# A change to a kernel

A Trainium2 kernel in raw Bass. Each change is traced through the code before it is run; then its result is given, and at the end why.

## The inputs

From the reference program:

~~~python
D_MODEL = 1024
BATCH = 1
SEQ = 512
DEPTH = 2
GRID_W = 64
CTX_LEN = 256
N_MIXERS = 2
N_MLA_LAYERS = (DEPTH + 1) // 2
N_GDN_LAYERS = DEPTH // 2
DEEPNORM_ALPHA = (2.0 * DEPTH) ** 0.25
DEEPNORM_BETA = (8.0 * DEPTH) ** -0.25
N_MOD = 6
LN_EPS = 1e-5
RMS_EPS = 1e-6
MLA_HEADS = D_MODEL // 128
MLA_Q_RANK = D_MODEL // 2
MLA_KV_RANK = D_MODEL // 4
MLA_NOPE = 128
MLA_ROPE = 64
MLA_V = 128
MLA_IN_W = MLA_Q_RANK + MLA_KV_RANK + MLA_ROPE
MLA_SCALE = (MLA_NOPE + MLA_ROPE) ** -0.5
Q_BLOCK = 128
ROPE_THETA = 10000.0
GDN_K_HEADS = D_MODEL // 128
GDN_V_HEADS = 2 * GDN_K_HEADS
GDN_DK = 128
GDN_DV = 128
GDN_KW = GDN_K_HEADS * GDN_DK
GDN_VW = GDN_V_HEADS * GDN_DV
GDN_QKV_W = 2 * GDN_KW + GDN_VW
GDN_IN_W = GDN_QKV_W + GDN_VW + 4 * GDN_V_HEADS
GDN_CONV = 5
CHUNK = 64
D_FF = int(math.ceil(8 * D_MODEL / 3 / 256)) * 256
N_MIXERS_2 = 3
EXPAND = 2
E_WIDTH = EXPAND * D_MODEL
HEAD_DIM = 128
N_Q_HEADS = E_WIDTH // HEAD_DIM
N_KV_HEADS = max(1, N_Q_HEADS // 4)
def setup_inputs(seed=0):
    out = dict(first_inputs(seed))
    for name, value in second_inputs(seed + 1).items():
        if name != "x":
            out[name + "_2"] = value
    return out
def setup_inputs(seed=0):
    import zlib
    import numpy as np
    out = dict(_drawn_inputs(seed))
    spreads = {}
    factors = {'ctx': 3.332,
     'b_mod': 6.288,
     'ln1_b': 4.061,
     'ln2_b': 3.774,
     'mla_q_norm': 8.0,
     'mla_kv_norm': 8.0,
     'gdn_norm': 8.0,
     'ctx_2': 8.0,
     'c_ctx_2': 5.061,
     'ada_b_2': 8.0,
     'attn_w_in_2': 2.947,
     'attn_sink_2': 8.0,
     's5_w_in_2': 4.284,
     's5_lam_re_2': 64.0,
     's5_lam_im_2': 64.0,
     's5_log_step_2': 64.0,
     's5_b_re_2': 64.0,
     's5_b_im_2': 64.0,
     's5_c_re_2': 64.0,
     's5_c_im_2': 64.0,
     's5_d_2': 4.739,
     's5_glu_w_2': 8.0,
     's5_glu_b_2': 64.0}
    for name, (base, spread) in spreads.items():
        noise = np.random.default_rng([zlib.crc32(name.encode()), seed]).standard_normal(out[name].shape)
        drawn = base * np.exp(spread * noise) if base else spread * noise
        out[name] = jnp.asarray(drawn.astype(out[name].dtype))
    for name, factor in factors.items():
        out[name] = (out[name] * factor).astype(out[name].dtype)
    return out
~~~

## The kernel

This version passes the check below. Parts that the changes do not touch are left out, as marked.

~~~python
import numpy as np
import concourse.bass as bass
from concourse import mybir
F32 = mybir.dt.float32
ACT = mybir.ActivationFunctionType
ALU = mybir.AluOpType
AX = mybir.AxisListType
D = 1024
LAT, CTX = 512, 256
T = LAT + CTX
KD = D // 128
GRID_W = 64
ALPHA = 4.0 ** 0.25
FF = 2816
KF = FF // 128
# ... lines 16 to 19 left out
BOTH = ((0, 512), (512, 768))
LATS = ((0, 512),)
LEVELS = 7
def pairs(eng, groups, body):
    for g in range(min(2, groups)):
        body(g, g, True)
    if groups > 3:
        with eng.Fori(1, groups // 2) as p:
            for s in range(2):
                body(p * 2 + s, s, False)
    if groups > 2 and groups % 2:
        body(groups - 1, 0, False)
def one(g):
    return bass.ds(g, 1)
def rows_of(dram, g):
    return dram[one(g), :, :].rearrange("o p n -> (o p) n")
# ... lines 36 to 42 left out
class Core:
    def __init__(self, nc, ins):
        self.nc, self.ins = nc, ins
# ... lines 46 to 50 left out
        self.tmp = f("tmp", 2, 2, T)
        self.mod = f("mod", 144, 4)
        self.vec = f("vec", ins["vecs"].shape[1])
        self.ones = f("ones", 128)
        self.ident = f("ident", 128)
        self.stat = f("stat", 2, T)
        self.area_size = (nc.sbuf_bytes_remaining // 4) - 64
        self.area = f("area", self.area_size)
        self.P = nc.alloc_psum_tensor("P", [128, 4, 1024], F32)
# ... lines 60 to 62 left out
        self.first = {}
        n = 0
        for name, _, _ in PRODUCTS:
# ... lines 66 to 68 left out
    def sem(self, name):
        self.sems += 1
        got = self.nc.alloc_semaphore(f"{name}_{self.sems}")
        self.live.append(got)
        return got
# ... lines 74 to 77 left out
    def view(self, at, *shape):
        n = int(np.prod(shape))
        assert at + n <= self.area_size, (at, shape, self.area_size)
        v = self.area[:, at:at + n]
        names = "abcd"[:len(shape)]
        if len(shape) > 1:
            v = v.rearrange(f"p ({' '.join(names)}) -> p {' '.join(names)}", **dict(zip(names[1:], shape[1:])))
        return v
    def load_slot(self, sp, name, g, slot):
        w = self.ins["w_" + name]
        n = w.shape[2]
        sp.dma_start(self.ring[:, slot, 0:n], rows_of(w, g)).then_inc(self.ring_ready[slot], 16)
    def prefetch(self, sp, name):
# ... lines 91 to 94 left out
        at = self.first[order[i]]
        for g in range(min(2, self.ins["w_" + order[i]].shape[0])):
            sp.wait_ge(self.mm_done, at + g - 1)
# ... lines 98 to 113 stand in the diff
    act_done, vec_done = c.sem(name + "_act_done"), c.sem(name + "_vec_done")
    freed = act_done if act_frees else vec_done
# ... lines 116 to 122 stand in the diff
                pool(eng)
        @block.tensor
        def _(pe):
            if pe_first:
                pe_first(pe)
            def body(g, s, first):
# ... lines 129 to 132 left out
                for j in range(per):
                    for a, b in segs:
                        for k in range(kt):
                            last = nc.tensor.matmul(
                                c.P[:, 2 * s + j, a:b], c.ring[:, slot, (j * kt + k) * 128:(j * kt + k + 1) * 128],
                                x[:, k, a:b], start=k == 0, stop=k == kt - 1)
                last.then_inc(c.mm_done, 1)
# ... lines 140 to 145 stand in the diff
                    eng.wait_ge(vec_done, g - 1)
                for j in range(per):
                    last = act(g, j, c.P[:, 2 * s + j, :], c.tmp[:, s, j, :])
                last.then_inc(act_done, 1)
            pairs(eng, groups, body)
        if vec:
            @block.vector
            def _(eng):
                def body(g, s, first):
                    eng.wait_ge(act_done, g + 1)
# ... lines 156 to 162 stand in the diff
    at, groups = c.first[name], c.ins["w_" + name].shape[0]
    copied = c.sem(name + "_copied")
    psum = c.P[:, :, :].rearrange("p a b -> p (a b)")
    with nc.Block() as block:
        @block.sync
        def _(sp):
            stream(c, sp, name, ahead)
# ... lines 170 to 184 left out
        def _(eng):
            def body(g, s, first):
                eng.wait_ge(c.mm_done, g + (at + 1))
                nc.scalar.activation(out[:, :, bass.ds(g * width, width)],
                                     psum[:, 2048 * s:2048 * s + T // 128 * width].rearrange("p (t n) -> p t n", n=width),
                                     ACT.Copy).then_inc(copied, 1)
            pairs(eng, groups, body)
def spread(ap, n, axis=1):
    return ap.unsqueeze(axis).broadcast_to([ap.shape[0], n, ap.shape[1]]) if axis == 1 else None
def normalise(c, name, src, kt, width, segs, eps, gain, shift=None, after=None):
# ... lines 195 to 201 left out
    with nc.Block() as block:
        @block.tensor
        def _(pe):
            if shift is not None:
                for a, b in segs:
                    for k in range(kt):
                        last = nc.tensor.matmul(ps_mean[:, a:b], c.ones[:, :], src[:, k, a:b], start=k == 0, stop=k == kt - 1)
                last.then_inc(s["mean"], 1)
            for k in range(kt):
                pe.wait_ge(s["sq"], k + 1)
                for a, b in segs:
                    last = nc.tensor.matmul(ps_var[:, a:b], c.ones[:, :], sq[k % 2][:, a:b], start=k == 0, stop=k == kt - 1)
                last.then_inc(s["sq_used"], 1)
# ... lines 215 to 231 left out
        def _(dve):
            if shift is not None:
                dve.wait_ge(s["mean"], 1)
                for k in range(kt):
                    nc.vector.scalar_tensor_tensor(out=src[:, k, 0:width], in0=ps_mean, scalar=-inv, in1=src[:, k, 0:width],
                                                   op0=ALU.mult, op1=ALU.add).then_inc(s["centred"], 1)
            dve.wait_ge(s["sq_used"], kt)
            nc.vector.tensor_scalar(sd, ps_var, inv, eps, ALU.mult, ALU.add).then_inc(s["var"], 1)
# ... lines 240 to 244 left out
            for k in range(kt):
                if shift is not None:
                    nc.vector.tensor_scalar(src[:, k, 0:width], src[:, k, 0:width], gain(k), shift(k),
                                            ALU.mult, ALU.add).then_inc(s["affine"], 1)
# ... lines 249 to 251 left out
def turn(c, name, x, blocks, tables, perm):
    nc = c.nc
    landed, partner, turned, kept, done = (c.sem(f"{name}_{n}") for n in ("landed", "partner", "turned", "kept", "done"))
# ... lines 255 to 257 left out
        def _(sp):
            sp.dma_start(tables[:, 0:2, :].rearrange("p a b -> p (a b)"), c.ins[perm[0]]).then_inc(landed, 16)
            sp.dma_start(perm_sb, c.ins[perm[1]]).then_inc(landed, 16)
        @block.tensor
        def _(pe):
            pe.wait_ge(landed, 32)
            for n in range(blocks):
                if n >= 4:
                    pe.wait_ge(turned, n - 3)
                nc.tensor.matmul(c.P[:, n % 4, 0:LAT], perm_sb, x[:, n, 0:LAT], start=True, stop=True).then_inc(partner, 1)
        @block.vector
        def _(dve):
            dve.wait_ge(landed, 32)
            for n in range(blocks):
                dve.wait_ge(partner, n + 1)
                if n >= 2:
                    dve.wait_ge(done, n - 1)
                nc.vector.tensor_tensor(c.tmp[:, n % 2, 0, 0:LAT], c.P[:, n % 4, 0:LAT], sin, ALU.mult).then_inc(turned, 1)
                nc.vector.tensor_tensor(x[:, n, 0:LAT], x[:, n, 0:LAT], cos, ALU.mult).then_inc(kept, 1)
                dve.wait_ge(turned, n + 1)
                dve.wait_ge(kept, n + 1)
                nc.vector.tensor_tensor(x[:, n, 0:LAT], x[:, n, 0:LAT], c.tmp[:, n % 2, 0, 0:LAT], ALU.add).then_inc(done, 1)
def attention(c, name, rounds, per, window, q, k, v, out, at, scale, rope=None, sink=None):
# ... lines 281 to 303 left out
    S = [c.P[:, 0, :], c.P[:, 1, :]]
    TP = c.P[:, 2, :]
    O = [c.P[:, 3, 0:128], c.P[:, 3, 512:640]]
    sem = {n: c.sem(f"{name}_{n}") for n in
           ("const", "staged", "head", "score", "masked", "top", "peak", "negpeak", "prob", "sinkexp", "total", "inv",
            "unit", "turned", "probT", "o", "ocopied")}
    with nc.Block() as block:
        if window:
            @block.sync
            def _(sp):
                sp.dma_start(mask, c.ins["window_mask"]).then_inc(sem["const"], 16)
# ... lines 315 to 332 left out
        def _(pe):
            def body(i, first):
                def score(n):
# ... lines 336 to 341 left out
                    segs = ([(512 - w, 512, tiles[0] * 128)] if w else []) + [(512, 768, 512)]
# ... lines 343 to 357 left out
                    last.then_inc(sem["turned"], 1)
# ... lines 359 to 384 left out
                        act.wait_ge(sem["turned"], i * U + (n - 2))
# ... lines 386 to 393 left out
                    act.wait_ge(sem["turned"], i * U + (n + 1))
# ... lines 395 to 417 left out
                            dve.wait_ge(sem["turned"], i * U + (n - 2))
# ... lines 419 to 448 left out
                def keep(n):
                    j, t, _ = units[n]
                    dve.wait_ge(sem["o"], i * U + (n + 1))
                    nc.vector.tensor_copy(out(i, j, t), O[n % 2].unsqueeze(1)).then_inc(sem["ocopied"], 1)
# ... lines 453 to 463 left out
    def __init__(self, c, name, per):
        self.sem, self.per = c.sem(name), per
# ... lines 466 to 475 left out
def gdn_gates(c, ba, cols, at):
    nc = c.nc
    N = 6 * 32
    tri = c.view(at, 2, 128)
    rows = c.view(at + 256, 2, 32)
# ... lines 481 to 485 left out
    flat = lambda x: x.rearrange("p t h -> p (t h)")
# ... lines 487 to 491 left out
        def _(sp):
            sp.dma_start(tri[:, :, :].rearrange("p a b -> p (a b)"), c.ins["tri"]).then_inc(s["landed"], 16)
            sp.dma_start(rows[:, :, :].rearrange("p a b -> p (a b)"), c.ins["gdn_rows"]).then_inc(s["landed"], 16)
# ... lines 495 to 554 left out
        def _(pe):
            pe.wait_ge(s["dve"], 7)
            for d in range(2):
                g = tdh(w[0])[:, :, d, :]
                nc.tensor.matmul(cum[:, 96 * d:96 * d + 96], tri[:, d, :], g, start=True, stop=True)
                last = nc.tensor.matmul(tot[:, 96 * d:96 * d + 96], c.ones[:, :], g, start=True, stop=True)
            last.then_inc(s["pe"], 1)
# ... lines 562 to 564 left out
    tmp = c.tmp[:, :, :, :].rearrange("p a b c -> p (a b c)")
    stat = c.stat[:, :, :].rearrange("p a b -> p (a b)")
# ... lines 567 to 576 left out
    S, XF, R, D1, Q1, EM = (slot(768 + 512 * n, 512) for n in range(6))
# ... lines 578 to 593 left out
    landed = c.sem("gdn_landed")
    colss, silu, sq, ss, sse, ssd, ssr, qk, vturn, vt, kturn, kt, gk = (
        F(n, p) for n, p in (("cols", 1), ("silu", 4), ("sq", 1), ("ss", 1), ("sse", 1), ("ssd", 1),
                             ("ssr", 1), ("qk", 1), ("vturn", 1), ("vt", 1), ("kturn", 1), ("kt", 1), ("gk", 1)))
    rows, dm, dt, dtm, lt0, lt, e0, x0, xturn, xcp = (
        F(n, STEPS) for n in ("rows", "dm", "dt", "dtm", "lt0", "lt", "e0", "x0", "xturn", "xcp"))
# ... lines 600 to 613 left out
        def _(sp):
            sp.dma_start(masks[:, :, :, :].rearrange("p a b c -> p (a b c)"), c.ins["level_masks"]).then_inc(landed, 16)
            sp.dma_start(tri[:, :, :].rearrange("p a b -> p (a b)"), c.ins["tri"]).then_inc(landed, 16)
# ... lines 617 to 867 left out
    flat = lambda x: x.rearrange("p a b -> p (a b)")
# ... lines 869 to 872 left out
        def _(sp):
            c.prefetch(sp, "gdn_ba")
        @block.scalar
        def _(act):
            for q in range(4):
                if q:
                    act.wait_ge(s["sum"], q)
                nc.scalar.activation(sq, o[:, 4 * q:4 * q + 4, 0:LAT], ACT.Square).then_inc(s["sq"], 1)
                act.wait_ge(s["var"], q + 1)
                nc.scalar.activation(flat(rs), flat(rs), ACT.Sqrt).then_inc(s["sd"], 1)
        @block.tensor
        def _(pe):
            for q in range(4):
                pe.wait_ge(s["sq"], q + 1)
                if q:
                    pe.wait_ge(s["var"], q)
                for n in range(4):
                    last = nc.tensor.matmul(psum[:, 512 * n:512 * n + 512], c.ones[:, :], sq[:, n, :], start=True, stop=True)
                last.then_inc(s["sum"], 1)
# ... lines 892 to 906 left out
S5_STEP = 8
S5_CHUNKS = T // S5_STEP
S5_CTX = CTX // S5_STEP
S5_POW = S5_STEP + 1
S5_HALF = 2 * 64 * S5_CHUNKS
def s5_scratch(c):
    dram = lambda name, *shape: c.nc.dram_tensor(name, shape, F32, kind="Internal").ap()
    c.s5 = {"fa": dram("s5_fa", S5_STEP, 2, 128, 128), "pc": dram("s5_pc", 16, 128, 160), "a8": dram("s5_a8", 128, 512),
            "b8": dram("s5_b8", 16, 128, 2048), "c9": dram("s5_c9", 16, 128, 2304), "fb": dram("s5_fb", 16, 128, 512),
            "us": dram("s5_us", 16, 128, T), "ys": dram("s5_ys", 16, 128, LAT), "e": dram("s5_e", 16, 128, 240),
            "h": dram("s5_h", 128, KD * LAT), "u": dram("s5_u", 128, KD * LAT)}
def s5_prepare(c):
    nc = c.nc
    s5_scratch(c)
    N, K = 128, S5_POW
    place = [0]
    take = lambda *shape: (c.view(place[0], *shape), place.__setitem__(0, place[0] + int(np.prod(shape))))[0]
    raw = take(3, N)
    step, grow, w3, turns, hi, lo, w8 = (take(N) for _ in range(7))
# ... lines 926 to 932 left out
    prod = take(S5_STEP, N)
    turned = take(16, N)
# ... lines 935 to 937 left out
    landed, dv, ac, pe_done, kept, stored = (c.sem("s5prep_" + n) for n in ("landed", "dve", "act", "pe", "kept", "stored"))
    banks = c.P[:, :, :].rearrange("p a b -> p (a b)")
    flat = lambda x: x.rearrange("p a b -> p (a b)")
    bdq = lambda x: x.rearrange("p k (b d q) -> p k b d q", d=2, q=4)
    with nc.Block() as block:
        @block.sync
        def _(sp):
            sp.dma_start(raw.rearrange("p a b -> p (a b)"), c.ins["s5_lam"]).then_inc(landed, 16)
            sp.wait_ge(kept, 4)
            sp.dma_start(c.s5["fa"].rearrange("r t x y -> x (r t) y"), turned).then_inc(stored, 16)
            sp.wait_ge(dv, 32)
            sp.dma_start(c.s5["pc"].rearrange("b p x -> p b x"), pcs).then_inc(stored, 16)
            sp.dma_start(c.s5["a8"], a8.rearrange("p a b c d -> p (a b c d)")).then_inc(stored, 16)
            sp.wait_ge(stored, 48)
        @block.scalar
        def _(act):
# ... lines 954 to 962 left out
            for n in range(4):
                act.wait_ge(pe_done, n + 1)
                nc.scalar.activation(turned[:, 4 * n:4 * n + 4, :].rearrange("p a b -> p (a b)"), banks[:, 512 * n:512 * n + 512],
                                     ACT.Copy).then_inc(kept, 1)
        @block.vector
        def _(dve):
# ... lines 969 to 1012 left out
            by = lambda x: x.unsqueeze(1).broadcast_to([128, S5_STEP, N])
# ... lines 1014 to 1042 left out
        def _(pe):
            pe.wait_ge(dv, 28)
            for n in range(4):
                for m in range(4 * n, 4 * n + 4):
                    last = nc.tensor.transpose(banks[:, 128 * m:128 * m + 128], fsel[:, m // 2, m % 2, :], c.ident[:, :])
                last.then_inc(pe_done, 1)
def s5_tables(c, pool, at, first, end):
# ... lines 1050 to 1056 stand in the diff
    tag = f"s5tab{first}_"
# ... lines 1058 to 1069 stand in the diff
        pool.dma_start(bz.rearrange("p a b c -> p (a b c)"), c.ins["s5_bz"][b]).then_inc(in_c, 16)
    def step(ins):
        ins.then_inc(made, 1)
        n[0] += 1
        pool.wait_ge(made, n[0])
    def times(out, tmp, re_, im_, a, b, sign):
# ... lines 1076 to 1094 stand in the diff
            pool.wait_ge(fb_out, 16 * done)
        cb = lambda part: cp[:, part].unsqueeze(2).broadcast_to([128, 8, S5_POW, 16])
# ... lines 1097 to 1102 stand in the diff
        small = prod.rearrange("p a b c -> p (a b c)")[:, 0:256].rearrange("p (a b) -> p a b", a=8)
        times(fb[:, 0], small, bz[:, 0], bz[:, 1], fp(0), fp(1), -1)
        times(fb[:, 1], small, bz[:, 0], bz[:, 1], fp(1), fp(0), 1)
        pool.dma_start(c.s5["fb"][b], fb.rearrange("p a b c -> p (a b c)")).then_inc(fb_out, 16)
        if b + 1 < end:
            load_c(b + 1)
    for sem in (b8_out, c9_out, fb_out):
        pool.wait_ge(sem, 16 * (end - first))
def s5_mixer(c):
    nc = c.nc
    NB, H, CH, CX = 16, 8, S5_CHUNKS, S5_CTX
    CL = CH - CX
    at = c.first["s5_in"]
    states = [c.view(0, 2, 64, CH), c.hu[:, :, :, :].rearrange("p a b c -> p (a b c)").rearrange("p (a n s) -> p a n s", a=2, n=64)]
# ... lines 1117 to 1120 left out
    b8 = [c.view(rest + 2048 * n, 2, 2, 8, 64) for n in range(2)]
# ... lines 1122 to 1125 left out
    c9 = [c.ring[:, n, 0:2304].rearrange("p (a d q k) -> p a d q k", a=2, d=2, q=4) for n in range(2)]
    staged = c.tmp[:, :, :, :].rearrange("p a b c -> p (a b c)").rearrange("p (n r s) -> p n r s", n=4, r=S5_STEP)
    stat = c.stat[:, :, :].rearrange("p a b -> p (a b)")
# ... lines 1129 to 1133 left out
    S = lambda name: c.sem("s5_" + name)
    spilled, const, skipped, in_kept, b_done, b_kept, chain, reloaded = (
        S(n) for n in ("spilled", "const", "skipped", "in_kept", "b_done", "b_kept", "chain", "reloaded"))
# ... lines 1137 to 1147 left out
    with nc.Block() as block:
        @block.sync
        def _(sp):
            lat = lambda x: x.rearrange("p (k t) -> p k t", k=KD)
            sp.dma_start(a8.rearrange("p h r a n -> p (h r a n)"), c.s5["a8"]).then_inc(const, 16)
            sp.dma_start(same, c.ins["s5_same"]).then_inc(const, 16)
            sp.dma_start(lat(c.s5["h"]), c.h[:, :, 0:LAT]).then_inc(spilled, 16)
            sp.dma_start(lat(c.s5["u"]), c.u[:, :, 0:LAT]).then_inc(spilled, 16)
            def rows_in(b):
                sp.wait_ge(in_kept, b + 1)
                sp.dma_start(c.s5["us"][b], staged[:, b % 4].rearrange("p r s -> p (r s)")).then_inc(us_out[b % 4], 16)
# ... lines 1159 to 1178 left out
            for b in range(NB):
                sp.wait_ge(y_kept, b + 1)
                sp.dma_start(c.s5["ys"][b], yst[b % 2]).then_inc(ys_out[b % 2], 16)
# ... lines 1182 to 1187 left out
            sp.dma_start(c.u[:, :, 0:LAT], lat(c.s5["u"])).then_inc(reloaded, 16)
            sp.dma_start(c.h[:, :, 0:LAT], lat(c.s5["h"])).then_inc(reloaded, 16)
# ... lines 1190 to 1193 left out
        def _(pool):
            for b in range(NB):
                if b >= 2:
                    pool.wait_ge(b_done, b - 1)
                pool.dma_start(b8[b % 2].rearrange("p a d g n -> p (a d g n)"), c.s5["b8"][b]).then_inc(b8_in[b % 2], 16)
# ... lines 1199 to 1223 left out
        def _(pe):
# ... lines 1225 to 1268 left out
            def outputs(b):
# ... lines 1270 to 1274 left out
                for q in range(4):
# ... lines 1276 to 1278 left out
                    for d in range(2):
                        for part in range(2):
                            n = 8 * (b % H) + 4 * d + q
                            of = 16 * (1 - d)
                            for e in range(2):
                                rows = slice(64 * e, 64 * e + 64)
# ... lines 1285 to 1306 left out
        def _(act):
            copy = lambda o, i: nc.scalar.activation(o, i, ACT.Copy)
            def rows_kept(g):
                act.wait_ge(c.mm_done, at + g + 1)
                for j in range(2):
# ... lines 1312 to 1314 left out
                    ps = c.P[:, 2 * (g % 2) + j, :]
                    to = staged[:, b % 4, ::-1, :].rearrange("p r s -> p s r")
                    copy(to[:, CX:CH, :], ps[:, 0:LAT].rearrange("p (s r) -> p s r", r=S5_STEP))
                    copy(to[:, 0:CX, :], ps[:, LAT:T].rearrange("p (s r) -> p s r", r=S5_STEP)).then_inc(in_kept, 1)
            def inputs_kept(b):
# ... lines 1320 to 1323 left out
                for part in range(2):
                    n = 8 * (b % H)
                    copy(x[:, part, n:n + 4, :], bank(4 * (b % 2) + part)[:, 0:4 * CH].rearrange("p (q s) -> p q s", q=4))
                    ps = bank(4 * (b % 2) + 2 + part)[:, 0:4 * CH].rearrange("p (q s) -> p q s", q=4)
# ... lines 1328 to 1330 left out
            def gelu(b):
                act.wait_ge(yt_in[b % 4], 128 * (b // 4 + 1))
                nc.scalar.activation(gel[:, b, :].rearrange("p (s j) -> p s j", j=S5_STEP),
                                     yt[:, b, :].rearrange("p (j s) -> p s j", j=S5_STEP), ACT.Gelu_apprx_tanh).then_inc(geld, 1)
# ... lines 1335 to 1359 left out
        def _(dve):
# ... lines 1361 to 1370 left out
            for half in range(2):
                dve.wait_ge(b_kept, H * (half + 1))
                x = states[half]
                for s in range(1, CH - 1):
                    seen = x[:, :, :, s - 1].unsqueeze(1).broadcast_to([128, 2, 2, 64])
                    step(tt(both, seen, a8[:, half], ALU.mult))
                    step(tt(added, both[:, 0], both[:, 1, ::-1, :], ALU.add))
                    ins = tt(x[:, :, :, s], x[:, :, :, s], added, ALU.add)
                    if s < CH - 2:
# ... lines 1380 to 1385 stand in the diff
        ("ln_g_20", 8), ("ln_b_20", 8), ("ln_g_21", 8), ("ln_b_21", 8),
        ("mla_q_norm", 4), ("mla_kv_norm", 2), ("gdn_norm", 1), ("s5_d", 16), ("s5_glu_b", 16), ("sink", 16), ("gdn_taps", 160)]
VEC_AT = {}
_at = 0
for _n, _w in VECS:
    VEC_AT[_n] = _at
    _at += _w
VEC_WIDTH = _at
def program(nc, ins, out):
    c = Core(nc, ins)
    P = c.P
# ... lines 1397 to 1481 stand in the diff
        segs = [(0, LAT), (LAT, T)][:len(conds)]
        return [(modcol(base + 8, cc), modcol(base, cc), a, b) for cc, (a, b) in zip(conds, segs)]
    def modulate(parts, loads=None):
        got = c.sem("ctx_landed")
        with nc.Block() as block:
            if loads is not None:
                @block.sync
                def _(sp):
                    sp.dma_start(h[:, :, LAT:T], loads.rearrange("p (k t) -> p k t", k=KD)).then_inc(got, 16)
            @block.scalar
            def _(act):
                if loads is not None:
                    act.wait_ge(got, 16)
                for k in range(KD):
                    for scale, add, a, b in parts:
                        act_fn(u[:, k, a:b], h[:, k, a:b], ACT.Identity, scale=scale(k), bias=add(k))
    def residual(name, x, gate, conds, segs, pool=None):
        per = c.shape_of(name)[1]
# ... lines 1500 to 1502 left out
            return last
        def vec(g, j, ps, tmp):
            w = T if len(conds) > 1 else LAT
# ... lines 1506 to 1512 stand in the diff
        def vec(g, j, ps, tmp):
            if j == 0:
                return None
# ... lines 1516 to 1518 left out
        def act_s(g, j, ps, tmp):
            return act(g, j, ps, tmp)
        def vec_s(g, j, ps, tmp):
            if j == 0:
                pairs_first[0] = tmp
# ... lines 1524 to 1530 stand in the diff
    def silu_times(dst, w):
        act = lambda g, j, ps, tmp: act_fn(tmp[:, 0:w], ps[:, 0:w], ACT.Silu)
        def vec(g, j, ps, tmp):
# ... lines 1534 to 1536 left out
    s5_prepare(c)
    modulate(modulated(0))
    rope_x, q_nope = area(0, 5, T), area(5 * T, 8, T)
# ... lines 1540 to 1546 stand in the diff
        def _(dve):
            vec_fn.tensor_copy(rope_x[:, 4, :], lat[:, 6, :]).then_inc(moved, 1)
    normalise(c, "q_rms", lat, 4, T, BOTH, 1e-6, vcol("mla_q_norm"))
    normalise(c, "kv_rms", lat[:, 4:6, :], 2, T, BOTH, 1e-6, vcol("mla_kv_norm"))
    qx = area(0, 13, T)
    def q_act(g, j, ps, tmp):
# ... lines 1553 to 1559 stand in the diff
        def _(act):
            act_fn(q_all[:, 0, :], k_hold, ACT.Copy)
# ... lines 1562 to 1564 left out
    attention(c, "mla", 4, 2, False,
# ... lines 1566 to 1570 left out
              rope=(lambda i: q_all[:, one(i + 1), :],
                    lambda j, a, b: q_all[64 * j:64 * j + 64, 0, a:b]))
    residual("mla_out", q_all[:, 5:13, :], 16, (0, 1), BOTH)
# ... lines 1574 to 1580 stand in the diff
    at = 32 * T
    cols = area(at, 8, 6, 6, 2, 2) if False else None
    cols_flat = area(at, 1152)
    cols = cols_flat.rearrange("p (k q t d v) -> p k q t d v", k=8, q=6, t=6, d=2)
# ... lines 1585 to 1591 left out
    def short_conv(g, j, ps, tmp):
# ... lines 1593 to 1600 left out
        for sh in (-2, -1, 1, 2):
            for a, b in BOTH:
                lo, hi = max(a, a - sh), min(b, b - sh)
# ... lines 1604 to 1614 left out
    head_norm(c, o_gdn, 0, c.vec[:, VEC_AT["gdn_norm"]:VEC_AT["gdn_norm"] + 1])
    modulate(modulated(48, (0,)))
# ... lines 1617 to 1629 stand in the diff
              q=lambda i, j: qk[:, one(i * 4 + j), :],
              k=lambda i, j, a, b: qk[:, one(i + 16), a:b].rearrange("p a b -> p (a b)"),
# ... lines 1632 to 1646 left out
    dense(c, "s5_z", u, LATS, *silu_times(y5, LAT), pe_first=lambda pe: pe.wait_ge(reloaded, 32))
# ... lines 1648 to 1650 left out
    with nc.Block() as block:
        @block.sync
        def _(sp):
            sp.dma_start(out.rearrange("p (k t) -> p k t", k=KD), h[:, :, 0:LAT]).then_inc(stored, 16)
            sp.wait_ge(stored, 16)
def blocks(w, per, width=128):
    k, n = w.shape
    b = w.reshape(k // 128, 128, n // (per * width), per, width)
    return np.ascontiguousarray(b.transpose(2, 1, 3, 0, 4)).reshape(n // (per * width), 128, -1)
# ... lines 1660 to 1691 left out
    out.update(rope_tables())
    return out
# ... lines 1694 to 1700 stand in the diff
    a["w_q_up"] = blocks(np.concatenate([q[:, :, 128:].reshape(512, 512), q[:, :, :128].reshape(512, 1024)], 1), 2)
    kv = x["mla_w_kv_up"][0].reshape(256, HEADS, 256)
# ... lines 1703 to 1712 left out
    rows = np.concatenate([x["gdn_a_log"][0].reshape(32), x["gdn_dt_bias"][0].reshape(32)])
# ... lines 1714 to 1724 left out
    cc = np.stack([x["s5_c_re_2"][0], x["s5_c_im_2"][0]]).reshape(2, 2, 16, 4, 2, 16, 64)
# ... lines 1726 to 1731 left out
    vec = {"sink": np.broadcast_to(x["attn_sink_2"][0], (128, 16)), "c": columns(x["c"][0]), "c_ctx": columns(x["c_ctx"]),
# ... lines 1733 to 1747 left out
    ins = {n: nc.dram_tensor("in_" + n, v.shape, F32, kind="ExternalInput").ap() for n, v in arrays.items()}
# ... lines 1749 to 1753 left out
~~~

## The check

Each version is built for the chip and then run in the instruction-level simulator with its race detector on. The run must end, and the outputs must be finite and agree with the reference within bounds. A version can fail by a data race, a semaphore race, a deadlock, NaN or inf, wrong values, a read of memory that it has not written, or a refusal by the build. The simulator fills memory that was never written with NaN and refuses most reads of bytes that still belong to an earlier tile. The race detector takes semaphore waits and drains, with what follows from them, as order. Queue order serves between TensorE's matmuls and transposes, except in the row-tile case below; on another engine it does not order a compute instruction's write after an earlier compute instruction's read, whatever the distance. It also counts as data races, when nothing orders them, two engines on one PSUM bank and 32-partition quadrant, reads included; two matmuls from different row tiles of one tiling mode into one bank and quadrant; and two Pool instructions in which different Q7 cores both read or both write the same 16 partitions, the cores being counted from each operand's start partition. A wait on an engine's compute instruction covers its earlier compute instructions. Most reads of SBUF or PSUM bytes last written under another tensor's name are refused, padding included.

## Change 1, to the kernel above

~~~diff
--- before.py
+++ after.py
@@ -98,16 +98,18 @@
             self.load_slot(sp, order[i], g, (at + g) % 2)
     def shape_of(self, name):
         return next((kt, per) for n, kt, per in PRODUCTS if n == name)
-def stream(c, sp, name, ahead=True):
+def stream(c, sp, name, ahead=True, more=None):
     at, groups = c.first[name], c.ins["w_" + name].shape[0]
     def body(g, s, first):
         if not first:
             sp.wait_ge(c.mm_done, g + (at - 1))
             c.load_slot(sp, name, g, (at + s) % 2)
+        if more:
+            more(sp, g)
     pairs(sp, groups, body)
     if ahead:
         c.prefetch(sp, name)
-def dense(c, name, x, segs, act, vec=None, act_frees=True, pool=None, pe_first=None):
+def dense(c, name, x, segs, act, vec=None, act_frees=True, pool=None, vector=None, mods=None, pe_first=None):
     nc = c.nc
     kt, per = c.shape_of(name)
     at, groups = c.first[name], c.ins["w_" + name].shape[0]
@@ -116,7 +118,7 @@
     with nc.Block() as block:
         @block.sync
         def _(sp):
-            stream(c, sp, name)
+            stream(c, sp, name, more=mods and mods.load)
         if pool:
             @block.gpsimd
             def _(eng):
@@ -140,6 +142,8 @@
             pairs(pe, groups, body)
         @block.scalar
         def _(eng):
+            if mods:
+                mods.conditions(eng)
             def body(g, s, first):
                 eng.wait_ge(c.mm_done, g + (at + 1))
                 if vec and not first:
@@ -156,7 +160,17 @@
                     for j in range(per):
                         last = vec(g, j, c.P[:, 2 * s + j, :], c.tmp[:, s, j, :])
                     last.then_inc(vec_done, 1)
-                pairs(eng, groups, body)
+                if not mods:
+                    pairs(eng, groups, body)
+                else:
+                    for g in range(groups):
+                        mods.products(eng, g)
+                        body(g, g % 2, g < 2)
+                    mods.finish(eng)
+        if vector:
+            @block.vector
+            def _(eng):
+                vector(eng)
 def dense_tokens(c, name, x, width, out, ahead=True):
     nc = c.nc
     kt, _ = c.shape_of(name)
@@ -1050,7 +1064,7 @@
     nc = c.nc
     take = lambda *shape: (c.view(place[0], *shape), place.__setitem__(0, place[0] + int(np.prod(shape))))[0]
     place = [at]
-    bn, fa, b8 = take(2, 1024), take(2, 1024), take(2, 1024)
+    bn, fa, b8 = take(2, 512), take(2, 512), take(2, 2, 512)
     prod = take(8, S5_POW, 16)
     c9 = take(2, 8, S5_POW, 16)
     cp, pc, bz, fb = take(2, 8, 16), take(160), take(2, 8, 32), take(2, 8, 32)
@@ -1058,12 +1072,12 @@
     in_b, in_c, made, b8_out, c9_out, fb_out = (c.sem(tag + n) for n in ("in_b", "in_c", "made", "b8_out", "c9_out", "fb_out"))
     tt = nc.gpsimd.tensor_tensor
     n = [0]
-    def load_b(b):
+    def load_b(b, d):
         for part in range(2):
-            pool.dma_start(fa[:, part, :], c.s5["fa"][:, part, 8 * b:8 * b + 8, :].rearrange("r a y -> r (a y)").unsqueeze(1)
-                           .broadcast_to([S5_STEP, 16, 1024])).then_inc(in_b, 16)
-        pool.dma_start(bn.rearrange("p a b -> p (a b)"), c.ins["s5_bn"][b, :, :].unsqueeze(0).broadcast_to([S5_STEP, 16, 2048])
-                       ).then_inc(in_b, 16)
+            rows = c.s5["fa"][:, part, 8 * b + 4 * d:8 * b + 4 * d + 4, :].rearrange("r a y -> r (a y)")
+            pool.dma_start(fa[:, part, :], rows.unsqueeze(1).broadcast_to([S5_STEP, 16, 512])).then_inc(in_b, 16)
+            cols = c.ins["s5_bn"][b, :, 1024 * part + 512 * d:1024 * part + 512 * d + 512]
+            pool.dma_start(bn[:, part, :], cols.unsqueeze(0).broadcast_to([S5_STEP, 16, 512])).then_inc(in_b, 16)
     def load_c(b):
         pool.dma_start(cp.rearrange("p a b c -> p (a b c)"), c.ins["s5_cp"][b]).then_inc(in_c, 16)
         pool.dma_start(pc, c.s5["pc"][b]).then_inc(in_c, 16)
@@ -1076,19 +1090,19 @@
         tt(out, re_, a, ALU.mult)
         step(tt(tmp, im_, b, ALU.mult))
         step(tt(out, out, tmp, ALU.add if sign > 0 else ALU.subtract))
-    load_b(first)
+    def make_b(b, d):
+        pool.wait_ge(in_b, 64 * (2 * (b - first) + d + 1))
+        flat = prod.rearrange("p a b c -> p (a b c)")[:, 0:512]
+        times(b8[:, 0, d, :], flat, bn[:, 0, :], bn[:, 1, :], fa[:, 0, :], fa[:, 1, :], -1)
+        times(b8[:, 1, d, :], flat, bn[:, 0, :], bn[:, 1, :], fa[:, 1, :], fa[:, 0, :], 1)
+    load_b(first, 0)
     load_c(first)
     for b in range(first, end):
         done = b - first
-        pool.wait_ge(in_b, 48 * (done + 1))
         if done:
             pool.wait_ge(b8_out, 16 * done)
-        flat = prod.rearrange("p a b c -> p (a b c)")[:, 0:1024]
-        times(b8[:, 0, :], flat, bn[:, 0, :], bn[:, 1, :], fa[:, 0, :], fa[:, 1, :], -1)
-        times(b8[:, 1, :], flat, bn[:, 0, :], bn[:, 1, :], fa[:, 1, :], fa[:, 0, :], 1)
-        pool.dma_start(c.s5["b8"][b], b8.rearrange("p a b -> p (a b)")).then_inc(b8_out, 16)
-        if b + 1 < end:
-            load_b(b + 1)
+        make_b(b, 0)
+        load_b(b, 1)
         pool.wait_ge(in_c, 48 * (done + 1))
         if done:
             pool.wait_ge(c9_out, 16 * done)
@@ -1097,6 +1111,10 @@
         pb = lambda part: (pc[:, 72 * part:72 * part + 72].rearrange("p (k e) -> p e k", e=8).unsqueeze(3)
                            .broadcast_to([128, 8, S5_POW, 16]))
         times(c9[:, 0], prod, cb(0), cb(1), pb(0), pb(1), 1)
+        make_b(b, 1)
+        pool.dma_start(c.s5["b8"][b], b8.rearrange("p a d n -> p (a d n)")).then_inc(b8_out, 16)
+        if b + 1 < end:
+            load_b(b + 1, 0)
         times(c9[:, 1], prod, cb(0), cb(1), pb(1), pb(0), -1)
         pool.dma_start(c.s5["c9"][b], c9.rearrange("p a b c d -> p (a b c d)")).then_inc(c9_out, 16)
         fp = lambda part: pc[:, 144 + 8 * part:152 + 8 * part].unsqueeze(2).broadcast_to([128, 8, 32])
@@ -1380,6 +1398,85 @@
                         step(ins)
                 ins.then_inc(halves, 1)
     return reloaded
+CONDS = 34 * T
+MOD_SLOT = 28160
+MOD_JUNK = 25000
+def mod_conds(n):
+    return (0, 1) if n < 96 else (2, 3)
+def mod_product(c, n, cc, weights, junk):
+    return c.nc.vector.scalar_tensor_tensor(out=junk, in0=weights, scalar=1.0, in1=c.view(CONDS, 2, D)[:, cc % 2, :],
+                                            op0=ALU.mult, op1=ALU.mult, accum_out=c.mod[:, n, cc:cc + 1])
+def mod_finish(c, dve, lo, hi, made, count):
+    while lo < hi:
+        end = next((n for n in range(lo, hi) if mod_conds(n) != mod_conds(lo)), hi)
+        cc = mod_conds(lo)
+        part = c.mod[:, lo:end, cc[0]:cc[-1] + 1]
+        dve.wait_ge(made, count)
+        c.nc.vector.tensor_tensor(part, part, c.vec[:, lo:end].unsqueeze(2).broadcast_to([128, end - lo, len(cc)]), ALU.add
+                                  ).then_inc(made, 1)
+        count += 1
+        for a in (8, 32, 56, 80, 104, 128):
+            x, y = max(a, lo), min(a + 8, end)
+            if x < y:
+                dve.wait_ge(made, count)
+                part = c.mod[:, x:y, cc[0]:cc[-1] + 1]
+                c.nc.vector.tensor_scalar(part, part, 1.0, None, ALU.add).then_inc(made, 1)
+                count += 1
+        lo = end
+    dve.wait_ge(made, count)
+def mod_stage(c, name, lo, hi, slots, junk):
+    landed = [c.sem(f"{name}_mod_landed{s}") for s in range(len(slots))]
+    made = c.sem(f"{name}_mod_made")
+    before = [sum(len(mod_conds(m)) for m in range(lo, n)) for n in range(lo, hi + 1)]
+    def pool(eng):
+        for n in range(lo, hi):
+            i = n - lo
+            if i >= len(slots):
+                eng.wait_ge(made, before[i - len(slots) + 1])
+            eng.dma_start(slots[i % len(slots)], c.ins["w_mod"][n]).then_inc(landed[i % len(slots)], 16)
+    def vector(eng):
+        for n in range(lo, hi):
+            i = n - lo
+            eng.wait_ge(landed[i % len(slots)], 16 * (i // len(slots) + 1))
+            for k, cc in enumerate(mod_conds(n)):
+                if i or k:
+                    eng.wait_ge(made, before[i] + k)
+                mod_product(c, n, cc, slots[i % len(slots)], junk).then_inc(made, 1)
+        mod_finish(c, eng, lo, hi, made, before[-1])
+    return pool, vector
+class ModStream:
+    def __init__(self, c, name, lo, groups, fresh=None):
+        self.c, self.lo, self.groups, self.fresh = c, lo, groups, fresh
+        self.landed = [c.sem(f"{name}_mod_landed{s}") for s in range(2)]
+        self.made, self.ready = c.sem(name + "_mod_made"), c.sem(name + "_mod_ready")
+        self.slots = [c.view(MOD_SLOT, D), c.stat[:, :, :].rearrange("p a b -> p (a b)")[:, 0:D]]
+        self.count = 0
+    def load(self, sp, g):
+        if self.fresh is not None and isinstance(g, int) and g == 0:
+            sp.dma_start(self.c.view(CONDS, 2 * D), self.c.ins["conds"][self.fresh:self.fresh + 1, :].broadcast_to([128, 2 * D])
+                         ).then_inc(self.ready, 16)
+        for e in range(2):
+            if not isinstance(g, int) or g:
+                sp.wait_ge(self.made, g * 4 + (2 * e - 2))
+            sp.dma_start(self.slots[e], rows_of(self.c.ins["w_mod"], g * 2 + (self.lo + e))).then_inc(self.landed[e], 16)
+    def conditions(self, act):
+        if self.fresh is not None:
+            act.wait_ge(self.ready, 16)
+            x = self.c.view(CONDS, 2 * D)
+            self.c.nc.scalar.activation(x, x, ACT.Silu).then_inc(self.ready, 1)
+    def products(self, dve, g):
+        if self.fresh is not None and g == 0:
+            dve.wait_ge(self.ready, 17)
+        for e in range(2):
+            n = self.lo + 2 * g + e
+            dve.wait_ge(self.landed[e], 16 * (g + 1))
+            for cc in mod_conds(n):
+                if self.count:
+                    dve.wait_ge(self.made, self.count)
+                mod_product(self.c, n, cc, self.slots[e], self.c.view(MOD_JUNK, D)).then_inc(self.made, 1)
+                self.count += 1
+    def finish(self, dve):
+        mod_finish(self.c, dve, self.lo, self.lo + 2 * self.groups, self.made, self.count)
 VECS = [("b_mod0", 48), ("b_mod1", 48), ("ada_b_20", 24), ("ada_b_21", 24),
         ("c", 8), ("c_ctx", 8), ("c_2", 8), ("c_ctx_2", 8),
         ("ln1_g0", 8), ("ln1_b0", 8), ("ln2_g0", 8), ("ln2_b0", 8), ("ln1_g1", 8), ("ln1_b1", 8), ("ln2_g1", 8), ("ln2_b1", 8),
@@ -1397,85 +1494,49 @@
     act_fn, vec_fn = nc.scalar.activation, nc.vector
     h, u, area = c.h, c.u, c.view
     vcol = lambda name: (lambda k: c.vec[:, VEC_AT[name] + k:VEC_AT[name] + k + 1])
-    landed, vec_landed, silu_c = c.sem("landed"), c.sem("vec_landed"), c.sem("silu_c")
-    DEEP = 8
-    rounds = ins["w_mod"].shape[0] // DEEP
-    mod_ready = [c.sem(f"mod_ready{s}") for s in range(DEEP)]
-    mod_done, mod_kept, bias_in = c.sem("mod_done"), c.sem("mod_kept"), c.sem("bias_in")
-    rows_out, turned = c.sem("mod_rows_out"), c.sem("mod_turned")
-    cond, rows, mod_ring = area(0, KD, 4), area(KD * 4, 2, 256)[0:4], area(KD * 4 + 512, DEEP, 2 * D)
-    banks = P[:, :, :].rearrange("p a b -> p (a b)")
-    def behind(eng, sem, r, g, by):
-        if not isinstance(r, int) or r * DEEP + g + 1 > by:
-            eng.wait_ge(sem, r * DEEP + (g + 1 - by))
-    def load_mod(eng, r, slots):
-        for g in slots:
-            if not (isinstance(r, int) and r == 0):
-                eng.wait_ge(mod_done, r * DEEP + (g + 1 - DEEP))
-            eng.dma_start(mod_ring[:, g, :], rows_of(ins["w_mod"], r * DEEP + g)).then_inc(mod_ready[g], 16)
+    landed, vec_landed, ctx_in, conds_in, silu_c, mod_made = (
+        c.sem(n) for n in ("landed", "vec_landed", "ctx_in", "conds_in", "silu_c", "mod_made"))
+    first_mods = 16
+    mod_landed = [c.sem(f"mod_landed{n}") for n in range(first_mods)]
+    conds = area(CONDS, 2 * D)
+    flat_stat = c.stat[:, :, :].rearrange("p a b -> p (a b)")
+    first_w = [area(D * n, D) for n in range(first_mods)]
     with nc.Block() as block:
         @block.sync
         def _(sp):
-            sp.dma_start(c.vec[:, :], ins["vecs"]).then_inc(vec_landed, 16)
-            sp.dma_start(c.ident[:, :], ins["ident"]).then_inc(vec_landed, 16)
-            pairs(sp, rounds, lambda r, s, first: load_mod(sp, r, range(0, DEEP, 2)))
-            c.load_slot(sp, "mla_in", 0, 0)
-            c.load_slot(sp, "mla_in", 1, 1)
+            sp.dma_start(conds, ins["conds"][0:1, :].broadcast_to([128, 2 * D])).then_inc(conds_in, 16)
+            for n in range(0, first_mods, 2):
+                sp.dma_start(first_w[n], ins["w_mod"][n]).then_inc(mod_landed[n], 16)
             sp.dma_start(h[:, :, 0:LAT], ins["x"].rearrange("p (k t) -> p k t", k=KD)).then_inc(landed, 16)
-            sp.dma_start(h[:, :, LAT:T], ins["ctx"].rearrange("p (k t) -> p k t", k=KD)).then_inc(landed, 16)
             sp.dma_start(c.ones[:, :], ins["ones"]).then_inc(landed, 16)
+            for g in range(2):
+                c.load_slot(sp, "mla_in", g, g)
         @block.gpsimd
         def _(pool):
-            pairs(pool, rounds, lambda r, s, first: load_mod(pool, r, range(1, DEEP, 2)))
-        @block.tensor
-        def _(pe):
-            pe.wait_ge(silu_c, 1)
-            def turn_rows(r, g):
-                behind(pe, rows_out, r, g, 0)
-                for j in range(2):
-                    last = nc.tensor.matmul(banks[:, 512 * (g % DEEP) + 256 + 4 * j:][:, 0:4],
-                                            rows[:, g % 2, j * 128:(j + 1) * 128], c.ident[0:4, 0:4], start=True, stop=True)
-                last.then_inc(turned, 1)
-            def body(r, s, first):
-                for g in range(DEEP):
-                    pe.wait_ge(mod_ready[g], r * 16 + 16)
-                    behind(pe, mod_kept, r, g, DEEP)
-                    for k in range(KD):
-                        last = nc.tensor.matmul(banks[0:4, 512 * g:512 * g + 256], cond[:, k, :],
-                                                mod_ring[:, g, :].rearrange("p (j k n) -> p j k n", j=2, k=KD)[:, :, k, :],
-                                                start=k == 0, stop=k == KD - 1)
-                    last.then_inc(mod_done, 1)
-                    if g or not (isinstance(r, int) and r == 0):
-                        turn_rows(r, g - 1)
-            pairs(pe, rounds, body)
-            turn_rows(rounds - 1, DEEP - 1)
+            for n in range(1, first_mods, 2):
+                pool.dma_start(first_w[n], ins["w_mod"][n]).then_inc(mod_landed[n], 16)
+            pool.dma_start(h[:, :, LAT:T], ins["ctx"].rearrange("p (k t) -> p k t", k=KD)).then_inc(ctx_in, 16)
         @block.scalar
         def _(act):
-            act.wait_ge(vec_landed, 32)
-            v = c.vec[:, VEC_AT["c"]:VEC_AT["c"] + 32].rearrange("p (c k) -> p k c", c=4)
-            act_fn(cond, v, ACT.Silu).then_inc(silu_c, 1)
-            def keep(r, g):
-                behind(act, turned, r, g, 0)
-                act_fn(c.mod[:, bass.ds(r * (2 * DEEP) + 2 * g, 2), :],
-                       banks[:, 512 * (g % DEEP) + 256:][:, 0:8].rearrange("p (b c) -> p b c", c=4), ACT.Copy).then_inc(mod_kept, 1)
-            def body(r, s, first):
-                for g in range(DEEP):
-                    behind(act, mod_done, r, g, 0)
-                    behind(act, turned, r, g, 2)
-                    act_fn(rows[:, g % 2, :], banks[0:4, 512 * g:512 * g + 256], ACT.Copy).then_inc(rows_out, 1)
-                    if g or not (isinstance(r, int) and r == 0):
-                        keep(r, g - 1)
-            pairs(act, rounds, body)
-            keep(rounds - 1, DEEP - 1)
+            act.dma_start(c.vec[:, :], ins["vecs"]).then_inc(vec_landed, 16)
+            act.dma_start(c.ident[:, :], ins["ident"]).then_inc(vec_landed, 16)
+            act.wait_ge(conds_in, 16)
+            act_fn(conds, conds, ACT.Silu).then_inc(silu_c, 1)
         @block.vector
         def _(dve):
-            dve.wait_ge(mod_kept, rounds * DEEP)
-            vec_fn.tensor_tensor(c.mod[:, :, :], c.mod[:, :, :], c.vec[:, 0:144].unsqueeze(2).broadcast_to([128, 144, 4]), ALU.add
-                                 ).then_inc(bias_in, 1)
-            dve.wait_ge(bias_in, 1)
-            for a in (8, 32, 56, 80, 104, 128):
-                vec_fn.tensor_scalar(c.mod[:, a:a + 8, :], c.mod[:, a:a + 8, :], 1.0, None, ALU.add)
-            dve.wait_ge(landed, 48)
+            dve.wait_ge(silu_c, 1)
+            made = 0
+            for n in range(first_mods):
+                dve.wait_ge(mod_landed[n], 16)
+                for cc in mod_conds(n):
+                    if made:
+                        dve.wait_ge(mod_made, made)
+                    mod_product(c, n, cc, first_w[n], flat_stat[:, 0:D]).then_inc(mod_made, 1)
+                    made += 1
+            dve.wait_ge(vec_landed, 32)
+            mod_finish(c, dve, 0, first_mods, mod_made, made)
+            dve.wait_ge(landed, 32)
+            dve.wait_ge(ctx_in, 16)
     def modcol(base, cond_):
         return lambda k: c.mod[:, base + k, cond_:cond_ + 1]
     def modulated(base, conds=(0, 1)):
@@ -1506,7 +1567,7 @@
             hk = h[:, one(g * per + j), 0:w]
             return vec_fn.scalar_tensor_tensor(out=hk, in0=hk, scalar=ALPHA, in1=tmp[:, 0:w].unsqueeze(1), op0=ALU.mult, op1=ALU.add)
         dense(c, name, x, segs, act, vec, pool=pool)
-    def feed_forward(layer, conds, segs, hidden, pools=(None, None)):
+    def feed_forward(layer, conds, segs, hidden, pools=(None, None), mods=None):
         w = T if len(conds) > 1 else LAT
         def act(g, j, ps, tmp):
             return act_fn(tmp[:, 0:w], ps[:, 0:w], ACT.Silu if j == 0 else ACT.Copy)
@@ -1524,7 +1585,7 @@
                 return None
             return vec_fn.tensor_tensor(hidden[:, one(g), 0:w], pairs_first[0][:, 0:w].unsqueeze(1), tmp[:, 0:w].unsqueeze(1), ALU.mult)
         pairs_first = [None]
-        dense(c, f"ffn_in{layer}", u, segs, act_s, vec_s, pool=pools[0])
+        dense(c, f"ffn_in{layer}", u, segs, act_s, vec_s, pool=pools[0], mods=mods)
         residual(f"ffn_out{layer}", hidden, layer * 48 + 40, conds, segs, pool=pools[1])
     def copy_to(dst, off=0, per=2, w=T):
         return lambda g, j, ps, tmp: act_fn(dst[:, one(g * per + (j + off)), 0:w], ps[:, 0:w].unsqueeze(1), ACT.Copy)
@@ -1540,7 +1601,9 @@
     lat = area(13 * T, 7, T)
     k_nope = area(20 * T, 8, T)
     v_tok = area(28 * T, 6, D)
-    dense(c, "mla_in", u, BOTH, copy_to(lat, per=1))
+    mod_slots = [c.tmp[:, :, :, :].rearrange("p a b c -> p (a b c)")[:, D * n:D * n + D] for n in range(3)] + [area(MOD_SLOT, D)]
+    early = mod_stage(c, "mla_in", 16, 48, mod_slots, flat_stat[:, 0:D])
+    dense(c, "mla_in", u, BOTH, copy_to(lat, per=1), pool=early[0], vector=early[1])
     moved = c.sem("k_rope_moved")
     with nc.Block() as block:
         @block.vector
@@ -1553,7 +1616,9 @@
         return act_fn(q_nope[:, one(g * 2 + j), :], ps[:, 0:T].unsqueeze(1), ACT.Copy)
     q_all = area(0, 13, T)
     k_hold = lat[:, 6, :]
-    dense(c, "q_up", lat, BOTH, lambda g, j, ps, tmp: act_fn(q_all[:, one(g * 2 + (j + 1)), :], ps[:, 0:T].unsqueeze(1), ACT.Copy))
+    late = mod_stage(c, "q_up", 48, 52, mod_slots, flat_stat[:, 0:D])
+    dense(c, "q_up", lat, BOTH, lambda g, j, ps, tmp: act_fn(q_all[:, one(g * 2 + (j + 1)), :], ps[:, 0:T].unsqueeze(1), ACT.Copy),
+          pool=late[0], vector=late[1])
     with nc.Block() as block:
         order = c.sem("rope_order")
         @block.scalar
@@ -1574,7 +1639,8 @@
     normalise(c, "ln1_0", h, 8, T, BOTH, 1e-5, vcol("ln1_g0"), vcol("ln1_b0"), after=(u, modulated(24)))
     hidden = area(0, KF, T)
     feed_forward(0, (0, 1), BOTH, hidden,
-                 (lambda pool: s5_tables(c, pool, KF * T, 0, 9), lambda pool: s5_tables(c, pool, KF * T, 9, 14)))
+                 (lambda pool: s5_tables(c, pool, KF * T, 0, 9), lambda pool: s5_tables(c, pool, KF * T, 9, 14)),
+                 mods=ModStream(c, "ffn_in0", 52, KF, fresh=0))
     normalise(c, "ln2_0", h, 8, T, BOTH, 1e-5, vcol("ln2_g0"), vcol("ln2_b0"), after=(u, modulated(48)))
     c.clear_sems()
     qkv = area(0, 32, T)
@@ -1617,13 +1683,15 @@
     dense(c, "gdn_z", u, LATS, *silu_times(o_gdn, LAT))
     residual("gdn_out", o_gdn, 48 + 16, (0,), LATS)
     normalise(c, "ln1_1", h, 8, LAT, LATS, 1e-5, vcol("ln1_g1"), vcol("ln1_b1"), after=(u, modulated(48 + 24, (0,))))
-    feed_forward(1, (0,), LATS, hidden, (lambda pool: s5_tables(c, pool, KF * T, 14, 16), None))
+    feed_forward(1, (0,), LATS, hidden, (lambda pool: s5_tables(c, pool, KF * T, 14, 16), None),
+                 mods=ModStream(c, "ffn_in1", 96, KF, fresh=1))
     normalise(c, "ln2_1", h, 8, LAT, LATS, 1e-5, vcol("ln2_g1"), vcol("ln2_b1"))
     c.clear_sems()
     modulate(modulated(96, (2, 3)), loads=ins["ctx_2"])
     qk = area(0, 20, T)
     v2 = area(20 * T, 6, 512)
-    dense(c, "att_qk", u, BOTH, copy_to(qk))
+    last = mod_stage(c, "att_qk", 140, 144, mod_slots, flat_stat[:, 0:D])
+    dense(c, "att_qk", u, BOTH, copy_to(qk), pool=last[0], vector=last[1])
     dense_tokens(c, "att_v", u, 256, v2)
     turn(c, "att_rope", qk, 20, area(24 * T, 3, 512), ("att_trig", "att_perm"))
     attention(c, "att", 4, 4, True,
@@ -1694,7 +1762,9 @@
 def layouts(x):
     a = constants()
     a["x"], a["ctx"], a["ctx_2"] = feature_major(x["x"][0]), feature_major(x["ctx"][0]), feature_major(x["ctx_2"][0])
-    a["w_mod"] = np.concatenate([blocks(w, 2) for w in (*x["w_mod"], *x["ada_w_2"])])
+    a["w_mod"] = np.concatenate([w.T.reshape(-1, 128, D) for w in (*x["w_mod"], *x["ada_w_2"])])
+    a["conds"] = np.stack([np.concatenate([x["c"][0].reshape(D), x["c_ctx"].reshape(D)]),
+                           np.concatenate([x["c_2"][0].reshape(D), x["c_ctx_2"].reshape(D)])])
     w = x["mla_w_in"][0]
     a["w_mla_in"] = blocks(np.concatenate([w, w[:, 768:832]], 1), 1)
     q = x["mla_w_q_up"][0].reshape(512, HEADS, 192)
~~~

### Trace

1. Hunks in order.
- `stream`/`dense`: hooks `more`, `mods`, `vector`.
- `s5_tables`: `bn` and `fa` are halved, `b8` becomes `(2, 2, 512)`, and part b is built in two halves; `in_b` is counted in 64s.
- New code: `CONDS`, `MOD_SLOT`, `MOD_JUNK`, `mod_product`, `mod_finish`, `mod_stage`, `ModStream`.
- `program`: the first block drops the PE modulation path and computes columns 0..15 on Vector.
- Stages: `mla_in` makes 16..47, `q_up` 48..51, `ffn_in0` 52..95, `ffn_in1` 96..139, `att_qk` 140..143.
- `layouts`: `w_mod` is now 144 blocks of [128, 1024], and `conds` is [2, 2048].

2. First block. `first_w` spans area words 0..16383, and `conds` is `34 * 768 = 26112`..28159. Each weight block has its own semaphore. Silu waits `conds_in` 16 and Vector waits `silu_c` 1. Junk is `flat_stat[:, 0:D]`, 1024 of 1536 words. Successive products wait `mod_made`, so the junk write-after-write is ordered. `landed` gets x and ones, which is 32, matching `dve.wait_ge(landed, 32)`; ctx has its own semaphore. The removed block held waits on `mod_done`, `rows_out` and `turned`, and all their users are removed too. Closed.

3. `mod_finish(0, 16)`: two products per column give made = 32. The bias add waits 32 and makes 33. The +1 on 8..15 waits 33 and makes 34, and the last line waits 34. For 52..96 every column has `(0, 1)`; 96..140 has `(2, 3)`. The +1 ranges 56, 80, 104 and 128 fall inside the stages that make them. Columns 8..15 and 32..39 are covered as well.

4. Layout: `w.T.reshape(-1, 128, D)` gives 48+48+24+24 = 144 blocks. Row p of block n holds output column 128n+p over the 1024 inputs, so the free-dim sum in `accum_out` lands at `c.mod[p, n, cc]`. `cc % 2` selects c or c_ctx, and `fresh` selects the row of `conds`. Consistent.

5. `mod_stage` at `mla_in`: the slots are three in `c.tmp` (words 0..3071 of 3072) and 28160..29183. Does the copy use tmp? `copy_to` writes only `dst`, and no `vec` is passed. For n=20, i=4, the Pool queue waits `before[1]` = 2, the two products of slot 0. Middle n=30, i=14: `before[11]` = 22, all products of i=0..10, so slot 2 is free. Last n=47, i=31: `before[28]` = 56. `v_tok` ends at 28*768 + 6144 = 27648.

6. Correction to the previous line: `28 * T` is 21504, so `v_tok` ends at 27648, past 26112. It therefore covers `CONDS` words 26112..27647. Is it written before `q_up` reads conditions? `v_tok` is produced by a token product whose call is in lines left out; `q_up` reads conditions for 48..51. Printed order shows `q_norm`, a `q_up` copy into `q_all`, then left-out or uncertain places. That write is not printed, so no finding rests on it. `fresh=0` reloads conditions for `ffn_in0`, which fits an overwrite by then.

7. `ModStream` semaphores. g=0 has no slot wait. g=1 waits made ≥ 2 and ≥ 4. A middle trip g=10 waits 38 and 40; the last, g=21, waits 82 and 84. Before group g, slot 0's last products end at 4(g-1)+2 = 4g-2 and slot 1's at 4g. Exact. Vector waits `landed[e]` 16(g+1), with one DMA in flight per slot. `ready` goes 16, then 17 after Silu.

8. Can the streams block one another? SP's group g load follows `mm_done` for group g-1. That PE group depends on older drains, and Vector runs products 0..g-1 before needing load g. The chain falls in g, so there is no cycle.

9. `s5_tables` counts: `load_b` issues 4 DMAs, 64 per half. For b=0: d=0 waits 64, d=1 waits 128; for b=8 (first 0), 1088 and 1152. `load_b(b, 1)` is issued after the final `step` wait of `make_b(b, 0)`, so `bn` and `fa` are free. The `b8_out` wait stands before `make_b(b, 0)`. Word order `(part, d, 512)` matches the mixer's `p a d g n`. `prod` is reused only between stepped products. Closed.

10. Where do the tables lie beside the new stream? `at = KF * T = 22 * 768 = 16896`:
- `bn` 16896..17919, `fa` ..18943, `b8` ..20991
- `prod` (1152) ..22143, `c9` (2304) ..24447
- `cp` (256) ..24703, `pc` (160) ..24863
- `bz` (512) 24864..25375, `fb` (512) 25376..25887

The end, 25888, lies below `CONDS` 26112, so conditions and `MOD_SLOT` are clear. The junk is `self.c.view(MOD_JUNK, D)` with `MOD_JUNK = 25000`, that is 25000..26023. It covers `bz` from word 25000 on and all of `fb`.

11. Is anything ordering the two? `ffn_in0` passes `pool=pools[0]` (tables 0..8) and `mods` to the same `dense`, in one Block. In group 0 Vector runs `mod_product(... self.c.view(MOD_JUNK, D))`, whose `out=junk` writes all 1024 words. It waits `ready` 17, `landed[e]` and `made`. Pool fills `bz` by `pool.dma_start(bz..., c.ins["s5_bz"][b])` in `load_c(first)`, reads it in `times(fb[:, 0], small, bz[:, 0], ...)`, writes `fb`, and DMAs it out. Its waits are `in_b`, `in_c`, its own `made` and the output semaphores. The two `made` semaphores are separate objects. The Trainium skill's overview says engines are independent and order only through semaphores. No wait joins these streams, so Vector's writes meet the `bz` DMA and the `fb` accesses unordered. There are 88 junk writes over the block.

12. The same happens in `ffn_in1` with tables 14..15. Values would also suffer, since `fb` and part of `bz` can hold products of weights and conditions; that is second to the race.

13. Space: the highest new view ends at 29184 words. Ring width and other buffers are in left-out lines, so the total cannot be formed.

14. Ranking: the junk overlap in step 11 is unordered on every schedule and is met in `ffn_in0`. The `v_tok` question in step 6 is left open. The forecast is a data race between Vector's junk writes and the Pool queue's `bz`/`fb` traffic.

Verdict before the run: it fails with a data race (chance of passing: 4 in 100).

### Result

The version failed with a data race.

~~~text
RaceCondition: Single-core race (core 0)
WRITE(area) without proper synchronization with prior op WRITE(area) that updates s5tab0_in_c_110 to 48, but this WRITE only waited on s5tab0_in_c_110 >= 0. The prior op is SDMA packets on SWDGE queue 0 (qPoolDynamic) engines 0,1,2,3,4,5,6,7,8,9,10,11,12,13,14,15 (#51 on engine 0).
Prior Instruction I-3015 :  PL DMACopy out=[dt.float32@area_set+24864:[[29296, 128], [1, 512]]] in=[dt.float32@in_s5_bz_set:[[512, 128], [1, 512]]] queue=qPoolDynamic mode=Copy oob_is_err=True cce_op=AluOpType.bypass single_packet=False ant_dge_precooked=False  update:S[s5tab0_in_c_110]+=16
Current Instruction I-3739 : DVE TensorScalarPtr wait:S[ffn_in0_mod_landed0_103]>=16 out=[dt.float32@area_set+25000:[[29296, 128], [1, 1024]], dt.float32@mod_set+208:[[576, 128], [1, 1]]] in=[dt.float32@area_set+28160:[[29296, 128], [1, 1024]], 1, dt.float32@area_set+26112:[[29296, 128], [1, 1024]]] op0=AluOpType.mult reverse0=False op1=AluOpType.mult reverse1=False apply_transpose=False is_tensor_scalar_addr=False is_scalar_tensor_tensor=True is_tensor_tensor_scan=False negate_second_output=False  update:S[ffn_in0_mod_made_105]++1
~~~

## Trying a fix

Step 11 found this. The prior write, `area`+24864 with 512 words, is the `bz` DMA; the DVE write at +25000 with 1024 words is `MOD_JUNK`. No free 1024-word stretch remains in `area`, so one staging slot must become the junk.

~~~diff
--- before.py
+++ after.py
@@ -1401,5 +1401,4 @@
 CONDS = 34 * T
 MOD_SLOT = 28160
-MOD_JUNK = 25000
 def mod_conds(n):
     return (0, 1) if n < 96 else (2, 3)
@@ -1450,5 +1449,5 @@
         self.landed = [c.sem(f"{name}_mod_landed{s}") for s in range(2)]
         self.made, self.ready = c.sem(name + "_mod_made"), c.sem(name + "_mod_ready")
-        self.slots = [c.view(MOD_SLOT, D), c.stat[:, :, :].rearrange("p a b -> p (a b)")[:, 0:D]]
+        self.slot, self.junk = c.view(MOD_SLOT, D), c.stat[:, :, :].rearrange("p a b -> p (a b)")[:, 0:D]
         self.count = 0
     def load(self, sp, g):
@@ -1457,7 +1456,7 @@
                          ).then_inc(self.ready, 16)
         for e in range(2):
-            if not isinstance(g, int) or g:
-                sp.wait_ge(self.made, g * 4 + (2 * e - 2))
-            sp.dma_start(self.slots[e], rows_of(self.c.ins["w_mod"], g * 2 + (self.lo + e))).then_inc(self.landed[e], 16)
+            if not isinstance(g, int) or g or e:
+                sp.wait_ge(self.made, g * 4 + 2 * e)
+            sp.dma_start(self.slot, rows_of(self.c.ins["w_mod"], g * 2 + (self.lo + e))).then_inc(self.landed[e], 16)
     def conditions(self, act):
         if self.fresh is not None:
@@ -1474,5 +1473,5 @@
                 if self.count:
                     dve.wait_ge(self.made, self.count)
-                mod_product(self.c, n, cc, self.slots[e], self.c.view(MOD_JUNK, D)).then_inc(self.made, 1)
+                mod_product(self.c, n, cc, self.slot, self.junk).then_inc(self.made, 1)
                 self.count += 1
     def finish(self, dve):
~~~

Junk moves to `c.stat`, clear of the tables in both feed-forward layers. The one slot, 28160..29183, is refilled only after `4g + 2e` products, exactly those issued before it. Vector reaches each product without needing a later load, so no cycle appears. The remaining risk is a fault hidden behind this race, in the unprinted areas of `s5_prepare` or the later stages. Chance of passing: 82 in 100.

The patched version passed the check.

The pass confirms that moving the junk to `c.stat` cures the race and that the refill counts `4g + 2e` hold in the simulator; the patched version was not run on a chip. It gives up part of the change: the second weight block no longer loads while the first is in use. "must become the junk" is too strong, since tighter Pool tables could also make room.

## Why change 1 failed

The rule is that engines run independently, so accesses by two of them to the same memory, at least one of them a write, need a semaphore between them. The Trainium skill's page "Trainium Architecture — The Big Picture" states it, and the message reports that no wait ordered Vector's write after the DMA from Pool's queue. Before the change Vector had no modulation product in this block, so it wrote no junk over Pool's tables.

A chip could be harmed too (not run). Junk landing in `bz` or `fb` between their fill and their use spoils the `fb` table, and no wait prevents it.

The trace in hindsight. Steps 10 and 11 decided it, and both hold when recounted, the 88 products included (44 columns, two conditions). Step 8 has one false detail: `sp.wait_ge(c.mm_done, g + (at - 1))` makes the load of group g follow group g-2, the last user of its ring slot, not group g-1. Its conclusion of no cycle stands, since the chain still falls in g.

Step 6 rested on left-out lines, and its "correction" leaves the figure of step 5, 27648, as it was. The patched version passes with those lines unchanged, which settles the `v_tok` doubt for the simulator. Step 13 could not form the total; the message gives an area row of 29296 words, above 29184. Step 12's second place, `ffn_in1` with tables 14 and 15, has the same overlap. The patched version removes it by the same move, since both calls take their junk from `ModStream`.

To carry over. When a change adds a fixed scratch offset used by one engine beside a sequentially packed layout used by another in the same block, add up every packed view to its end and compare it with each new range, write-only junk outputs included. Where two ranges overlap, look for a wait that orders the accesses.
